# A change to a kernel

A Trainium2 kernel in Tile for eight cores. Each change is traced through the code before it is run; then its result is given, and at the end why.

## The inputs

From the reference program:

~~~python
D_MODEL = 2048
BATCH = 1
SEQ = 256
DEPTH = 1
ATT_WIDTH = D_MODEL // 2
ATT_HEAD_DIM = 64
ATT_HEADS = ATT_WIDTH // ATT_HEAD_DIM
ATT_KV_HEADS = 4
ATT_KV_WIDTH = ATT_KV_HEADS * ATT_HEAD_DIM
WINDOW = 128
ATT_BLOCK = 128
ML_WIDTH = D_MODEL // 2
ML_HEADS = 4
ML_HEAD_DIM = ML_WIDTH // ML_HEADS
ML_CHUNK = 64
CONV_WIDTH = 4
F_BIAS_LO = 3.0
F_BIAS_HI = 6.0
N_BRANCHES = 2
PEER_HEADS = 8
N_KEYS = 128
N_EXPERTS = N_KEYS * N_KEYS
PEER_KEY_DIM = 128
PEER_TOPK_HALF = 16
PEER_TOPK = 16
PEER_TOKEN_BLOCK = 128
EPS = 1e-6
NEG_INF = -1e30
IN_SIZES = (ATT_WIDTH, ATT_KV_WIDTH, ATT_KV_WIDTH,
            ML_WIDTH, ML_WIDTH, ML_WIDTH, ML_WIDTH, ML_HEADS, ML_HEADS,
            N_BRANCHES * D_MODEL)
IN_WIDTH = sum(IN_SIZES)
F_OFFSET = ATT_WIDTH + 2 * ATT_KV_WIDTH + 4 * ML_WIDTH + ML_HEADS
kernel_name = "hybrid_swa_mlstm_peer_block"
_drawn_inputs = setup_float32
def setup_float32(seed: int = 0) -> dict:
    key = jax.random.key(0)
    ks = jax.random.split(key, 20)
    f32 = jnp.float32
    def nrm(k, shape, scale):
        return jax.random.normal(k, shape, f32) * scale
    Dp = DEPTH
    b_in = nrm(ks[3], (Dp, IN_WIDTH), 0.02)
    b_in = b_in.at[:, F_OFFSET:F_OFFSET + ML_HEADS].add(jnp.linspace(F_BIAS_LO, F_BIAS_HI, ML_HEADS))
    return {
        "x": nrm(ks[0], (BATCH, SEQ, D_MODEL), 1.0),
        "norm_mix_g": 1.0 + nrm(ks[1], (Dp, D_MODEL), 0.02),
        "w_in": nrm(ks[2], (Dp, D_MODEL, IN_WIDTH), D_MODEL ** -0.5),
        "b_in": b_in,
        "conv_w": nrm(ks[4], (Dp, CONV_WIDTH, 2 * ML_WIDTH), CONV_WIDTH ** -0.5),
        "conv_b": nrm(ks[5], (Dp, 2 * ML_WIDTH), 0.02),
        "q_norm_g": 1.0 + nrm(ks[6], (Dp, ATT_HEAD_DIM), 0.02),
        "k_norm_g": 1.0 + nrm(ks[7], (Dp, ATT_HEAD_DIM), 0.02),
        "sinks": nrm(ks[8], (Dp, ATT_HEADS), 0.5),
        "ml_norm_g": 1.0 + nrm(ks[9], (Dp, ML_WIDTH), 0.02),
        "w_proj_att": nrm(ks[10], (Dp, ATT_WIDTH, D_MODEL), ATT_WIDTH ** -0.5),
        "w_proj_ml": nrm(ks[11], (Dp, ML_WIDTH, D_MODEL), ML_WIDTH ** -0.5),
        "w_out": nrm(ks[12], (Dp, D_MODEL, D_MODEL), D_MODEL ** -0.5),
        "norm_ffn_g": 1.0 + nrm(ks[13], (Dp, D_MODEL), 0.02),
        "w_peer_q": nrm(ks[14], (Dp, D_MODEL, PEER_HEADS * 2 * PEER_KEY_DIM), D_MODEL ** -0.5),
        "peer_keys": nrm(ks[15], (Dp, PEER_HEADS, 2, N_KEYS, PEER_KEY_DIM), PEER_KEY_DIM ** -0.5),
        "peer_u": nrm(ks[16], (Dp, N_EXPERTS, D_MODEL), D_MODEL ** -0.5),
        "peer_v": nrm(ks[17], (Dp, N_EXPERTS, D_MODEL), PEER_HEADS ** -0.5),
    }
def setup_float32(seed=0):
    import zlib
    import numpy as np
    out = dict(_drawn_inputs(seed))
    spreads = {}
    factors = {'norm_mix_g': 2.693,
     'conv_b': 36.402,
     'q_norm_g': 6.733,
     'k_norm_g': 6.597,
     'sinks': 143.628,
     'ml_norm_g': 15.082,
     'norm_ffn_g': 13.741}
    for name, (base, spread) in spreads.items():
        noise = np.random.default_rng([zlib.crc32(name.encode()), seed]).standard_normal(out[name].shape)
        drawn = base * np.exp(spread * noise) if base else spread * noise
        out[name] = __import__('jax').numpy.asarray(drawn.astype(out[name].dtype))
    for name, factor in factors.items():
        out[name] = (out[name] * factor).astype(out[name].dtype)
    return out
def setup_inputs():
    return {k: jnp.asarray(v).astype(jnp.bfloat16) for k, v in setup_float32(0).items()}
~~~

## The kernel

This version passes the check below. Parts that the changes do not touch are left out, as marked.

~~~python
import numpy as np
import concourse.bass as bass
import concourse.tile as tile
from concourse import mybir
F32 = mybir.dt.float32
F16 = mybir.dt.float16
BF = mybir.dt.bfloat16
U32 = mybir.dt.uint32
A = mybir.AluOpType
ACT = mybir.ActivationFunctionType
AX = mybir.AxisListType
EIGHT = ("core_a", "core_b", "hbm")
GROUPS = [list(range(8))]
EPS = 1e-6
# ... lines 15 to 28 left out
def kernel(tc: tile.TileContext, ins: dict, outs: list) -> None:
    nc = tc.nc
    V, S, G, T, D = nc.vector, nc.scalar, nc.gpsimd, nc.tensor, nc.sync
# ... lines 32 to 34 left out
    b_in = ins["b_in"]
    pid = D.partition_id()
    head = pid // 2
    S_pid = S.partition_id()
    S_head = S_pid // 2
# ... lines 40 to 48 left out
    ET = mybir.EngineType
# ... lines 50 to 54 left out
    ):
        def sb(shape, dt, name, tag=None):
            return kp.tile(shape, dt, name=name, tag=tag or name)
        def bank(name):
            return pm.tile([128, 512], F32, name=name, tag="bank")
        identb = sb([128, 128], BF, "identb")
        identh = sb([128, 128], F16, "identh")
        identf = sb([128, 128], F32, "identf")
# ... lines 63 to 68 left out
        G.affine_select(out=trif[:, 0:128], in_=trif[:, 0:128], pattern=[[1, 128]], compare_op=A.is_ge,
                        fill=0.0, base=0, channel_multiplier=-1)
        mbig = sb([128, 256], F32, "mbig")
        G.memset(mbig[:], 0.0)
        G.affine_select(out=mbig[:, 0:128], in_=mbig[:, 0:128], pattern=[[1, 128]], compare_op=A.is_ge,
                        fill=1e30, base=0, channel_multiplier=-1)
        mattn = sb([128, 2, 256], BF, "mattn")
        G.memset(mattn[:], 0.0)
        for h in range(2):
            G.affine_select(out=mattn[:, h, 0:128], in_=mattn[:, h, 0:128], pattern=[[1, 128]],
                            compare_op=A.is_gt, fill=NEG, base=0, channel_multiplier=-1)
            G.affine_select(out=mattn[:, h, 128:256], in_=mattn[:, h, 128:256], pattern=[[-1, 128]],
                            compare_op=A.is_ge, fill=NEG, base=0, channel_multiplier=1)
        onesh = sb([128, 128], F16, "onesh")
        G.memset(onesh[:], 1.0)
        onesb = sb([128, 128], BF, "onesb")
        G.memset(onesb[:], 1.0)
        onesf = sb([128, 128], F32, "onesf")
        G.memset(onesf[:], 1.0)
        iota2 = sb([128, 128, 2], F16, "iota2")
        G.iota(iota2[:], pattern=[[1, 128], [0, 2]], base=0, channel_multiplier=0,
               allow_small_or_imprecise_dtypes=True)
        iota16 = sb([128, 16], F16, "iota16")
        G.iota(iota16[:], pattern=[[1, 16]], base=0, channel_multiplier=0,
               allow_small_or_imprecise_dtypes=True)
        phalf = sb([128, 8], F32, "phalf")
        G.memset(phalf[:], -0.5)
        uT = [sb([128, 16, 128], BF, f"uT{e}") for e in range(16)]
        xownT = sb([128, 2, 256], BF, "xownT")
        sbc = sb([128, 256], F32, "sbc")
        scol = sb([128, 2], F32, "scol")
        r1 = sb([128, 2], F32, "r1")
        x2 = sb([128, 2, 256], F32, "x2")
        x2hi = sb([128, 2, 256], BF, "x2hi")
        x2lo = sb([128, 2, 256], BF, "x2lo")
        keysT = sb([128, 2, 128], BF, "keysT")
        li2 = sb([128, 16, 2], F16, "li2")
        pcol = sb([128, 48], F32, "pcol")
        wq_p = sb([128, 16, 256], BF, "wq_p", "wq_Am")
        yall = sb([128, 8, 516], F16, "yall", "y_WA")
        early = tc.sbuf_pool(name="early", bufs=1)
        ep = early.__enter__()
        def se(shape, dt, name, tag=None):
            return ep.tile(shape, dt, name=name, tag=tag or name)
        def after(inst, gate):
            if gate is not None:
                tc.add_manual_dep(inst.ins, gate.ins.name,
                                  mybir.DependencyInfo(mybir.DependencyClass.Sync, mybir.DependencyReason.DATA),
                                  reason="paced load")
        def wload(dst, c0, n):
            return D.dma_start(out=dst, in_=w_in[:, bass.ds(c0, n)].rearrange("(k p) c -> p k c", p=128))
        def u_load(e, gate=None):
            after(D.dma_start(out=uT[e][:].rearrange("p k f -> p (k f)"),
# ... lines 122 to 128 stand in the diff
                    V.tensor_copy(uT[e][:, 0:8, :], ps[:])
                else:
                    S.copy(uT[e][:, 8:16, :], ps[:])
        ms = tc.manual_schedule(engines={ET.PE, ET.Activation, ET.SP})
        ms.__enter__()
# ... lines 134 to 175 stand in the diff
        D.dma_start(out=gqk[:, 1, :], in_=ins["k_norm_g"][0:1, :].partition_broadcast(128))
        snk_b = se([128, 2], BF, "snk_b")
        D.dma_start(out=snk_b[:], in_=ins["sinks"][0:1, :].partition_broadcast(128))
        tab = se([128, 26], F32, "tab")
        D.dma_start(out=tab[:], in_=tab_d[bass.ds(pid, 1), :].partition_broadcast(128))
        sel = tab[:, 0:8]
# ... lines 182 to 220 stand in the diff
        def qk_proj(m):
            w = wmq if m < 2 else wmk
            ps = bank("qkps")
            for k in range(16):
                T.matmul(ps[:, 0:256], lhsT=w[:, k, (m % 2) * 128:(m % 2 + 1) * 128], rhs=xT[:, k, :],
                         start=k == 0, stop=k == 15)
            S.activation(xpre[:, m, 3:259], ps[:, 0:256], ACT.Identity, bias=pcol[:, 20 + m:21 + m])
        def qk_conv(m):
            pc = bank("cvps")
            for i in range(4):
                T.matmul(pc[:, 0:256], lhsT=diag[:, m * 4 + i, :], rhs=xpre[:, m, i:i + 256], start=i == 0, stop=i == 3)
            S.activation(qkT[:, m, :], pc[:, 0:256], ACT.Silu, bias=pcol[:, 16 + m:17 + m])
# ... lines 233 to 239 left out
        wg0 = se([128, 16, 256], BF, "wg0", "w_a")
        wg1 = se([128, 16, 256], BF, "wg1", "w_b")
        qd = se([128, 2, 128], F16, "qd")
        kd = se([128, 2, 2, 128], F16, "kd")
        G.memset(kd[:], 0.0)
# ... lines 245 to 254 left out
        V.tensor_scalar(out=gqs[:], in0=gqk[:, 0, :], scalar1=0.125, scalar2=None, op0=A.mult)
# ... lines 256 to 258 left out
        def att_proj(t):
            ps = bank("atps")
            T.matmul(ps[:, 0:264], lhsT=onesb[:], rhs=brow[:, 0:264], start=True, stop=False)
            for k in range(16):
                T.matmul(ps[:, 0:264], lhsT=xT[:, k, t * 128:(t + 1) * 128], rhs=wat[:, k, :], start=False, stop=k == 15)
            V.tensor_tensor(out=ift[:, t, :], in0=ps[:, 256:264], in1=sel, op=A.mult)
            V.tensor_reduce(out=iff[:, t, :], in_=ift[:, t, :].rearrange("p (a b) -> p a b", b=4), axis=AX.X, op=A.add)
            S.activation(sq3[:, t, :], ps[:, 0:192], ACT.Square, scale=0.125)
            V.tensor_reduce(out=ss3[:, t, :], in_=sq3[:, t, :].rearrange("p (h d) -> p h d", d=64), axis=AX.X, op=A.add)
            V.tensor_scalar(out=ss3[:, t, :], in0=ss3[:, t, :], scalar1=EPS, scalar2=None, op0=A.add)
            G.tensor_tensor(out=rr3[:, t, :], in0=ss3[:, t, :], in1=phalf[:, 0:3], op=A.pow)
            S.copy(va[:, t, :], ps[:, 192:256])
# ... lines 271 to 276 left out
        def mv_proj(t):
            ps = bank("mvps")
            T.matmul(ps[:, 0:256], lhsT=onesb[:], rhs=brow[:, 264:520], start=True, stop=False)
            for k in range(16):
                T.matmul(ps[:, 0:256], lhsT=xT[:, k, t * 128:(t + 1) * 128], rhs=wmv[:, k, :], start=False, stop=k == 15)
            S.copy(vm[:, t, :], ps[:, 0:256])
        att_proj(0)
        qk_conv(1)
        att_proj(1)
# ... lines 286 to 302 stand in the diff
        wou = se([128, 16, 256], BF, "wou", "w_d")
        D.dma_start(out=wpa, in_=ins["w_proj_att"][0].rearrange("(k p) c -> p k c", p=128))
        D.dma_start(out=wpm, in_=ins["w_proj_ml"][0].rearrange("(k p) c -> p k c", p=128))
        D.dma_start(out=wou[:], in_=ins["w_out"][0].rearrange("(k p) c -> p k c", p=128))
        xown = se([128, 2, 256], BF, "xown")
# ... lines 308 to 315 stand in the diff
        lfb = se([128, 2, 128], F32, "lfb", "t1_lfb")
        nlb = se([128, 2, 128], F32, "nlb", "t1_nlb")
        for t in range(2):
            V.tensor_scalar(out=ibc[:, t, :], in0=onesf[:], scalar1=iff[:, t, 0:1], scalar2=None, op0=A.mult)
            V.tensor_scalar(out=lfb[:, t, :], in0=onesf[:], scalar1=lf[:, t:t + 1], scalar2=None, op0=A.mult)
            V.tensor_scalar(out=nlb[:, t, :], in0=onesf[:], scalar1=lf[:, t:t + 1], scalar2=-1.0, op0=A.mult, op1=A.mult)
        pF = bank("pF")
# ... lines 323 to 326 left out
        T.matmul(pF[:, 256:384], lhsT=ibc[:, 0, :], rhs=identf[:], start=False, stop=False)
        T.matmul(pF[:, 384:512], lhsT=ibc[:, 1, :], rhs=identf[:], start=False, stop=True)
# ... lines 329 to 332 left out
        S.copy(Fb[:], pF[:, 0:256])
        V.tensor_tensor_scan(out=cb[:], data0=ab[:], data1=ab[:], initial=-3e38, op0=A.max, op1=A.max)
        acol = se([128, 2], F32, "acol")
        atmp = se([128, 128], F32, "atmp")
        for t in range(2):
            V.tensor_tensor(out=atmp[:], in0=ab[:, t * 128:(t + 1) * 128], in1=identf[:], op=A.mult)
            V.tensor_reduce(out=acol[:, t:t + 1], in_=atmp[:], axis=AX.X, op=A.add)
        Dm = se([128, 384], F32, "Dm")
# ... lines 341 to 346 stand in the diff
        S.activation(em[:], em[:], ACT.Exp, scale=-1.0)
        qT = se([128, 256], F16, "qT")
        kT = se([128, 2, 256], F16, "kT")
        for t in range(2):
            ps = pt.tile([128, 3, 128], F16, name="qkt", tag="tp")
            T.transpose(ps[:, 0, :], qd[:, t, :], identh[:])
            for h in range(2):
                T.transpose(ps[:, 1 + h, :], kd[:, t, h, :], identh[:])
            V.tensor_copy(qT[:, t * 128:(t + 1) * 128], ps[:, 0, :])
            V.tensor_copy(kT[:, :, t * 128:(t + 1) * 128], ps[:, 1:3, :])
        pS = bank("pS")
# ... lines 358 to 362 left out
        V.scalar_tensor_tensor(out=Sc[:], in0=pS[:, 0:384], scalar=1.0 / 16.0, in1=Dm[:], op0=A.mult, op1=A.mult)
        pn = [se([128, 2, 256], F16, f"pn{t}") for t in range(2)]
        def att_soft(t):
            nk = 128 if t == 0 else 256
            mo = 128 if t == 0 else 0
            ps = bank("sps")
            for h in range(2):
                o_ = ps[:, h * nk:(h + 1) * nk]
                T.matmul(o_, lhsT=identb[:], rhs=mattn[:, h, mo:256], start=True, stop=False)
# ... lines 372 to 381 left out
            for h in range(2):
                S.activation(pe_[:, h, 0:nk], ps[:, h * nk:(h + 1) * nk], ACT.Exp, bias=mx[:, h:h + 1], accum_out=z[:, h:h + 1])
            S.activation(es[:], es[:], ACT.Exp)
            V.tensor_tensor(out=z[:], in0=z[:], in1=es[:], op=A.add)
            V.reciprocal(z[:], z[:])
            for h in range(2):
# ... lines 388 to 400 stand in the diff
            T.matmul(pN[:, h * 256 + 128:(h + 1) * 256], lhsT=vm[:, 1, h * 128:(h + 1) * 128], rhs=Sc[:, 256:384], start=False, stop=True)
        sqn = se([128, 512], BF, "sqn")
        S.activation(sqn[:], pN[:], ACT.Square)
        hn = se([128, 256], F32, "hn", "t1_lfb")
        hn2 = se([128, 256], F32, "hn2", "t1_nlb")
        V.tensor_scalar(out=hn[:], in0=pN[:, 0:256], scalar1=hsel[:, 0:1], scalar2=None, op0=A.mult)
        V.scalar_tensor_tensor(out=hn2[:], in0=pN[:, 256:512], scalar=hsel[:, 1:2], in1=hn[:], op0=A.mult, op1=A.add)
        send1 = se([128, 2, 256], F16, "send1")
        pav = bank("pav")
        def att_out(t):
            nkt = 1 + t
            pT_ps = pt.tile([128, 4, 128], F16, name="pT_ps", tag="tp")
            pT = se([128, 4, 128], F16, f"pT{t}")
            for h in range(2):
                for j in range(nkt):
                    T.transpose(pT_ps[:, h * nkt + j, :], pn[t][:, h, j * 128:(j + 1) * 128], identh[:])
            V.tensor_copy(pT[:, 0:2 * nkt, :], pT_ps[:, 0:2 * nkt, :])
            return pT
        def att_av(t, pT):
            nkt = 1 + t
            for h in range(2):
                for j in range(nkt):
                    T.matmul(pav[h * 64:(h + 1) * 64, t * 128:(t + 1) * 128], lhsT=va[:, j, :], rhs=pT[:, h * nkt + j, :],
# ... lines 424 to 429 stand in the diff
        T.matmul(pD[:, 256:512], lhsT=onesb[:], rhs=sqn[:, 0:256], start=True, stop=False)
        T.matmul(pD[:, 256:512], lhsT=onesb[:], rhs=sqn[:, 256:512], start=False, stop=True)
# ... lines 432 to 434 left out
        V.tensor_tensor(out=dd[:], in0=dd[:], in1=em[:], op=A.max)
        V.scalar_tensor_tensor(out=dd[:], in0=dd[:], scalar=EPS, in1=dd[:], op0=A.mult, op1=A.mult)
        V.scalar_tensor_tensor(out=R[:], in0=pD[:, 256:512], scalar=1.0 / 256.0, in1=dd[:], op0=A.mult, op1=A.add)
        V.tensor_scalar(out=R[:], in0=R[:], scalar1=1e-18, scalar2=1e18, op0=A.max, op1=A.min)
        S.activation(R[:], R[:], ACT.Ln)
        V.scalar_tensor_tensor(out=R[:], in0=R[:], scalar=0.5, in1=so[:], op0=A.mult, op1=A.add)
        S.activation(R[:], R[:], ACT.Exp, scale=-1.0)
        V.scalar_tensor_tensor(out=send1[:, 1, :], in0=hn2[:], scalar=pcol[:, 29:30], in1=R[:], op0=A.mult, op1=A.mult)
        att_av(1, pT1)
        att_av(0, pT0)
        V.tensor_copy(send1[:, 0, :], pav[:, 0:256])
        e1 = se([128, 8, 2, 256], F16, "e1", "x_e1")
# ... lines 447 to 453 stand in the diff
            ps = bank("gps")
# ... lines 455 to 460 stand in the diff
                T.transpose(pxo[:, m * 2 + t, :], xown[:, t, m * 128:(m + 1) * 128], identb[:])
        V.tensor_copy(xownT[:].rearrange("p m (t q) -> p (m t) q", t=2), pxo[:])
        pkT = pt.tile([128, 2, 128], BF, name="pkT", tag="tp")
        for c in range(2):
            T.transpose(pkT[:, c, :], keys[:, c, :], identb[:])
        V.tensor_copy(keysT[:], pkT[:])
        sd = se([128, 2], F32, "sd")
        V.tensor_scalar(out=sd[:], in0=r1[:], scalar1=1.0, scalar2=None, op0=A.add)
        V.reciprocal(sd[:], sd[:])
        V.tensor_tensor(out=scol[:], in0=sd[:], in1=r1[:], op=A.mult)
        psb = bank("psb")
        sdg = se([128, 2, 128], F32, "sdg")
        for t in range(2):
            V.tensor_scalar(out=sdg[:, t, :], in0=identf[:], scalar1=scol[:, t:t + 1], scalar2=None, op0=A.mult)
            T.matmul(psb[:, t * 128:(t + 1) * 128], lhsT=onesf[:], rhs=sdg[:, t, :], start=True, stop=True)
        V.tensor_copy(sbc[:], psb[:, 0:256])
        pA = bank("pA")
        pM = bank("pM")
        gate = None
        for m in range(2):
            for k in range(8):
                g_ = T.matmul(pA[:, m * 256:(m + 1) * 256], lhsT=wpa[:, k, m * 128:(m + 1) * 128], rhs=e1[:, k, 0, :], start=k == 0, stop=k == 7)
# ... lines 483 to 491 stand in the diff
        for m in range(2):
            V.scalar_tensor_tensor(out=mg1[:, m * 256:(m + 1) * 256], in0=gt[:, m, :], scalar=1.0, in1=pA[:, m * 256:(m + 1) * 256],
                                   op0=A.add, op1=A.mult)
            V.scalar_tensor_tensor(out=mg2[:, m * 256:(m + 1) * 256], in0=gt[:, 2 + m, :], scalar=1.0, in1=pM[:, m * 256:(m + 1) * 256],
                                   op0=A.add, op1=A.mult)
            V.tensor_tensor(out=send2[:, m, :], in0=mg1[:, m * 256:(m + 1) * 256], in1=mg2[:, m * 256:(m + 1) * 256], op=A.add)
        e2 = se([128, 8, 2, 256], F16, "e2", "x_e2")
# ... lines 499 to 505 stand in the diff
        for m in range(2):
            for k in range(16):
# ... lines 508 to 518 stand in the diff
        for m in range(2):
            V.scalar_tensor_tensor(out=x2[:, m, :], in0=pO2[:, m * 256:(m + 1) * 256], scalar=0.5, in1=xownT[:, m, :], op0=A.mult, op1=A.add)
# ... lines 521 to 527 stand in the diff
                T.matmul(pq[:, t:t + 1], lhsT=sqz[:, m, t * 128:(t + 1) * 128], rhs=onesh[:, 0:1], start=m == 0, stop=m == 1)
        V.tensor_scalar(out=send3[:, 512:514], in0=pq[:, 0:2], scalar1=1.0 / 256.0, scalar2=None, op0=A.mult)
        V.scalar_tensor_tensor(out=send3[:, 514:516], in0=pq[:, 0:2], scalar=1.0 / 256.0, in1=send3[:, 512:514],
                               op0=A.mult, op1=A.subtract)
        V.tensor_copy(x2hi[:], x2[:])
        V.tensor_tensor(out=x2lo[:], in0=x2[:], in1=x2hi[:], op=A.subtract)
# ... lines 534 to 541 stand in the diff
        lp = late.__enter__()
        bpool = tc.sbuf_pool(name="bpool", bufs=2)
        bp = bpool.__enter__()
        def sl(shape, dt, name, tag=None):
            return lp.tile(shape, dt, name=name, tag=tag or name)
# ... lines 547 to 552 stand in the diff
        ss4 = sl([128, 4], F32, "ss4")
        V.tensor_reduce(out=ss4[:], in_=yall[:, :, 512:516].rearrange("p r t -> p t r"), axis=AX.X, op=A.add)
        V.tensor_tensor(out=ss2[:], in0=ss4[:, 0:2], in1=ss4[:, 2:4], op=A.add)
# ... lines 556 to 595 stand in the diff
        tif = sl([128, 4, 16], F16, "tif")
        cand = sl([128, 2, 256], F32, "cand")
        cand2 = sl([128, 2, 256], F32, "cand2")
        cv = sl([128, 2, 16], F32, "cv")
        cp = sl([128, 2, 16], U32, "cp")
        pau = sl([128, 2, 2, 16], U32, "pau")
        paf = sl([128, 2, 2, 16], F16, "paf")
        pk = sl([128, 2, 3, 16], F16, "pk")
        eq = sl([128, 16, 16], F16, "eq")
# ... lines 605 to 610 stand in the diff
                V.max(tv[:, a, 0:8], sc[:, a, :])
                V.max_index(ti[:, a, 0:8], tv[:, a, 0:8], sc[:, a, :])
                V.match_replace(sc2[:, a, :], tv[:, a, 0:8], sc[:, a, :], -3e38)
                V.max(tv[:, a, 8:16], sc2[:, a, :])
                V.max_index(ti[:, a, 8:16], tv[:, a, 8:16], sc2[:, a, :])
            V.tensor_copy(tif[:, 2 * t:2 * t + 2, :], ti[:, 2 * t:2 * t + 2, :])
            V.tensor_tensor(out=cand[:, t, :].rearrange("p (a b) -> p a b", b=16),
                            in0=tv[:, 2 * t, :].unsqueeze(2).to_broadcast([128, 16, 16]),
                            in1=tv[:, 2 * t + 1, :].unsqueeze(1).to_broadcast([128, 16, 16]), op=A.add)
            V.max(cv[:, t, 0:8], cand[:, t, :])
            V.max_index(cp[:, t, 0:8], cv[:, t, 0:8], cand[:, t, :])
# ... lines 622 to 630 stand in the diff
            for c in range(2):
                V.tensor_tensor(out=eq[:], in0=paf[:, t, c, :].unsqueeze(2).to_broadcast([128, 16, 16]),
                                in1=iota16[:].unsqueeze(1).to_broadcast([128, 16, 16]), op=A.is_equal)
# ... lines 634 to 639 stand in the diff
            ppk = pt.tile([16, 3, 128], F16, name="ppk", tag="tp")
# ... lines 641 to 651 stand in the diff
            a_ = Am[:, t * 64:(t + 1) * 64, :, :]
# ... lines 653 to 658 left out
        def w_piece(q):
            t, qq = q // 4, q % 4
            if qq == 0:
                am_build(t)
                Wt[t] = sb([128, 16, 128], F16, f"Wt{t}", f"uT{t}")
            Bm = bp.tile([128, 16, 128, 2], F16, name="Bm", tag="Bm")
            V.tensor_tensor(out=Bm[:], in0=iota2[:].unsqueeze(1).to_broadcast([128, 16, 128, 2]),
                            in1=ijg[t][:, 1, qq * 32:(qq + 1) * 32].rearrange("p (a b) -> p a b", b=2).unsqueeze(2).to_broadcast([128, 16, 128, 2]),
                            op=A.is_equal)
            pw = pu.tile([128, 512], F32, name="pw", tag="up")
            for tt in range(32):
                T.matmul(pw[:, tt * 16:(tt + 1) * 16], lhsT=Bm[:, tt // 2, :, tt % 2], rhs=Am[:, q * 16 + tt // 2, :, tt % 2],
                         start=True, stop=True)
# ... lines 672 to 705 stand in the diff
        fin = [sl([128, 256], BF, f"fin{t}") for t in range(2)]
        fall = [sb([128, 8, 256], BF, f"fall{t}", f"uT{8 + t}") for t in range(2)]
        def down(t, d4):
            ps = bank("ops")
            for j in range(4):
                d = d4 * 4 + j
                for i in range(16):
                    T.matmul(ps[:, j * 128:(j + 1) * 128], lhsT=vt[:, i, d * 128:(d + 1) * 128], rhs=WA[t][:, i, :],
                             start=i == 0, stop=i == 15)
            V.tensor_copy(oT[t][:, d4 * 4:d4 * 4 + 2, :].rearrange("p a f -> p (a f)"), ps[:, 0:256])
            S.copy(oT[t][:, d4 * 4 + 2:d4 * 4 + 4, :].rearrange("p a f -> p (a f)"), ps[:, 256:512])
# ... lines 717 to 721 left out
        def finish(t):
            ps = bank("fps")
            for m in range(2):
                o_ = ps[:, m * 128:(m + 1) * 128]
                T.matmul(o_, lhsT=x2hi[:, m, t * 128:(t + 1) * 128], rhs=identb[:], start=True, stop=False)
                T.matmul(o_, lhsT=x2lo[:, m, t * 128:(t + 1) * 128], rhs=identb[:], start=False, stop=False)
                for r in range(8):
                    T.matmul(o_, lhsT=oR[t][:, r, m * 128:(m + 1) * 128], rhs=identb[:], start=False, stop=r == 7)
            V.tensor_copy(fin[t][:], ps[:, 0:256])
            with tc.collective(replica_groups=GROUPS, shared_outs=[fall[t][:]], sems=1) as cc:
# ... lines 732 to 749 stand in the diff
        bpool.__exit__(None, None, None)
        late.__exit__(None, None, None)
~~~

## The check

Each version is built for the chip and then run in the instruction-level simulator with its race detector on. The run must end, and the outputs must be finite and agree with the reference within bounds. A version can fail by a data race, a semaphore race, a deadlock, NaN or inf, wrong values, a read of memory that it has not written, or a refusal by the build. The simulator fills memory that was never written with NaN and refuses most reads of bytes that still belong to an earlier tile. Tile gives a tile its slot at its first write; tiles of one tag take their slots in the order in which the code first writes them, while other ready work may be reordered; a deadlock over slots is found when the kernel is built.

## Change 1, to the kernel above

~~~diff
--- before.py
+++ after.py
@@ -122,7 +122,7 @@
                               in_=ins["peer_u"][0, e * 128:(e + 1) * 128, :]), gate)
         def u_flip(e):
             for hf in range(2):
-                ps = pu.tile([128, 8, 128], BF, name="ups", tag="up")
+                ps = (pu if hf == 0 else pm).tile([128, 8, 128], BF, name="ups", tag="up" if hf == 0 else "bank")
                 for k in range(8):
                     T.transpose(ps[:, k, :], uT[e][:, hf * 8 + k, :], identb[:])
                 if hf == 0:
@@ -134,42 +134,42 @@
         xt = se([128, 2, 2048], BF, "xt", "x_e1")
         for t in range(2):
             D.dma_start(out=xt[:, t, :], in_=x[t * 128:(t + 1) * 128, :])
-        prow = se([128, 128], BF, "prow")
-        G.memset(prow[:], 0.0)
+        prow = se([48, 128], BF, "prow")
+        cw = ins["conv_w"][0]
+        def bload(q, hd, j, n, c0):
+            q.dma_start(out=prow[j:j + n, :], in_=b_in[0, bass.ds(c0, n * 128)].rearrange("(k p) -> k p", p=128))
         S.dma_start(out=prow[32:48, :], in_=ins["norm_mix_g"][0].rearrange("(k p) -> k p", p=128))
-        cw = ins["conv_w"][0]
-        for j, base in ((0, 0), (1, 1024)):
-            for m in range(2):
-                S.dma_start(out=prow[j * 8 + m * 4:j * 8 + m * 4 + 4, :], in_=cw[:, bass.ds(base + m * 128 + S_head * 256, 128)])
-        for j, base in ((0, 0), (1, 1024)):
-            S.dma_start(out=prow[16 + 2 * j:18 + 2 * j, :],
-                        in_=ins["conv_b"][0, bass.ds(base + S_head * 256, 256)].rearrange("(k p) -> k p", p=128))
-        def bload(j, n, c0):
-            S.dma_start(out=prow[j:j + n, :], in_=b_in[0, bass.ds(c0, n * 128)].rearrange("(k p) -> k p", p=128))
-        bload(20, 2, 1536 + S_head * 256)
-        bload(22, 2, 2560 + S_head * 256)
-        bload(24, 1, 4608 + S_pid * 128)
-        bload(25, 2, 5640 + S_pid * 256)
-        bload(27, 2, 7688 + S_pid * 256)
-        S.dma_start(out=prow[29:30, :], in_=ins["ml_norm_g"][0:1, :])
-        S.dma_start(out=prow[30:32, :], in_=ins["norm_ffn_g"][0].rearrange("(k p) -> k p", p=128))
+        for j, base in ((1, 1024), (0, 0)):
+            S.dma_start(out=prow[j * 8:j * 8 + 8, :].rearrange("(t m) p -> t m p", m=2),
+                        in_=cw[:, bass.ds(base + S_head * 256, 256)].rearrange("t (m p) -> t m p", p=128))
+        bload(S, S_head, 22, 2, 2560 + S_head * 256)
+        bload(S, S_head, 20, 2, 1536 + S_head * 256)
+        S.preload_act_table_set("silu_and_others")
         wat = se([128, 16, 264], BF, "wat", "w_d")
         wmk = se([128, 16, 256], BF, "wmk", "w_a")
         wmq = se([128, 16, 256], BF, "wmq", "w_b")
         wmv = se([128, 16, 256], BF, "wmv", "w_c")
         wo = se([128, 16, 128], BF, "wo")
         wload(wmk[:], 2560 + head * 256, 256)
+        for j, base in ((0, 0), (1, 1024)):
+            D.dma_start(out=prow[16 + 2 * j:18 + 2 * j, :],
+                        in_=ins["conv_b"][0, bass.ds(base + head * 256, 256)].rearrange("(k p) -> k p", p=128))
+        bload(D, head, 24, 1, 4608 + pid * 128)
+        bload(D, head, 25, 2, 5640 + pid * 256)
+        bload(D, head, 27, 2, 7688 + pid * 256)
+        D.dma_start(out=prow[29:30, :], in_=ins["ml_norm_g"][0:1, :])
+        D.dma_start(out=prow[30:32, :], in_=ins["norm_ffn_g"][0].rearrange("(k p) -> k p", p=128))
         wload(wmq[:], 1536 + head * 256, 256)
         wload(wat[:, :, 0:128], pid * 128, 128)
+        wload(wat[:, :, 128:192], 1024 + head * 64, 64)
+        wload(wat[:, :, 192:256], 1280 + head * 64, 64)
+        wload(wat[:, :, 256:264], 5632, 8)
         brow = se([128, 520], BF, "brow")
         G.memset(brow[:], 0.0)
         D.dma_start(out=brow[0:1, 256:264], in_=b_in[0:1, 5632:5640])
         D.dma_start(out=brow[0:1, 0:128], in_=b_in[0:1, bass.ds(pid * 128, 128)])
         D.dma_start(out=brow[0:1, 128:192], in_=b_in[0:1, bass.ds(1024 + head * 64, 64)])
         D.dma_start(out=brow[0:1, 192:256], in_=b_in[0:1, bass.ds(1280 + head * 64, 64)])
-        wload(wat[:, :, 128:192], 1024 + head * 64, 64)
-        wload(wat[:, :, 192:256], 1280 + head * 64, 64)
-        wload(wat[:, :, 256:264], 5632, 8)
         D.dma_start(out=brow[0:1, 264:520], in_=b_in[0:1, bass.ds(3584 + head * 256, 256)])
         gqk = se([128, 2, 64], BF, "gqk")
         D.dma_start(out=gqk[:, 0, :], in_=ins["q_norm_g"][0:1, :].partition_broadcast(128))
@@ -182,39 +182,44 @@
         hsel = tab[:, 8:10]
         wload(wmv[:], 3584 + head * 256, 256)
         wload(wo[:], 4608 + pid * 128, 128)
-        for e in range(3):
-            u_load(e)
+        u_load(0)
+        u_load(1)
         xn = se([128, 2, 2048], F16, "xn", "x_e2")
-        ssx = se([128, 2], F32, "ssx")
-        for t in range(2):
-            S.activation(xn[:, t, :], xt[:, t, :], ACT.Square, scale=2048.0 ** -0.5, accum_out=ssx[:, t:t + 1])
-            V.tensor_scalar(out=ssx[:, t:t + 1], in0=ssx[:, t:t + 1], scalar1=EPS, scalar2=None, op0=A.add)
-            G.tensor_tensor(out=r1[:, t:t + 1], in0=ssx[:, t:t + 1], in1=phalf[:, 0:1], op=A.pow)
+        ssx = se([128, 2, 2], F32, "ssx")
+        ssv = se([128, 2], F32, "ssv")
+        for t in range(2):
+            S.activation(xn[:, t, 0:1024], xt[:, t, 0:1024], ACT.Square, scale=2048.0 ** -0.5, accum_out=ssx[:, t, 0:1])
+            V.scalar_tensor_tensor(out=xn[:, t, 1024:2048], in0=xt[:, t, 1024:2048], scalar=1.0 / 2048.0, in1=xt[:, t, 1024:2048],
+                                   op0=A.mult, op1=A.mult, accum_out=ssx[:, t, 1:2])
+            V.scalar_tensor_tensor(out=ssv[:, t:t + 1], in0=ssx[:, t, 0:1], scalar=EPS, in1=ssx[:, t, 1:2], op0=A.add, op1=A.add)
+            G.tensor_tensor(out=r1[:, t:t + 1], in0=ssv[:, t:t + 1], in1=phalf[:, 0:1], op=A.pow)
             V.tensor_scalar(out=xn[:, t, :], in0=xt[:, t, :], scalar1=r1[:, t:t + 1], scalar2=None, op0=A.mult)
         pps = pt.tile([128, 48], BF, name="pps", tag="tp")
-        T.transpose(pps[:], prow[0:48, :], identb[0:48, 0:48])
-        V.tensor_copy(pcol[:], pps[:])
-        gmix = pcol[:, 32:48]
+        xT = se([128, 16, 256], F16, "xT")
+        xps = [pm.tile([128, 4, 256], F16, name="xps", tag="bank") for kq in range(4)]
+        for t in range(2):
+            for kq in range(4):
+                for k4 in range(4):
+                    k = kq * 4 + k4
+                    T.transpose(xps[kq][:, k4, t * 128:(t + 1) * 128], xn[:, t, k * 128:(k + 1) * 128], identh[:])
+            if t == 0:
+                T.transpose(pps[:], prow[:], identb[0:48, 0:48])
+                V.tensor_copy(pcol[:], pps[:])
+                gmix = pcol[:, 32:48]
+        for kq in range(4):
+            for k4 in range(4):
+                k = kq * 4 + k4
+                if k4 % 2 == 0:
+                    S.activation(xT[:, k, :], xps[kq][:, k4, :], ACT.Copy, scale=gmix[:, k:k + 1])
+                else:
+                    V.tensor_scalar(out=xT[:, k, :], in0=xps[kq][:, k4, :], scalar1=gmix[:, k:k + 1], scalar2=None, op0=A.mult)
         diag = se([128, 16, 128], BF, "diag")
         for m in (2, 3, 0, 1):
             for i in range(4):
-                c0 = (m // 2) * 8 + (m % 2) * 4 + i
+                c0 = (m // 2) * 8 + i * 2 + m % 2
                 V.tensor_scalar(out=diag[:, m * 4 + i, :], in0=identb[:], scalar1=pcol[:, c0:c0 + 1], scalar2=None, op0=A.mult)
         gbh = se([128, 4], F32, "gbh")
         V.tensor_scalar(out=gbh[:], in0=pcol[:, 25:29], scalar1=0.5, scalar2=None, op0=A.mult)
-        xT = se([128, 16, 256], F16, "xT")
-        for kq in range(4):
-            ps = pt.tile([128, 4, 256], F16, name="xps", tag="tp")
-            for t in range(2):
-                for k4 in range(4):
-                    k = kq * 4 + k4
-                    T.transpose(ps[:, k4, t * 128:(t + 1) * 128], xn[:, t, k * 128:(k + 1) * 128], identh[:])
-            for k4 in range(4):
-                k = kq * 4 + k4
-                if k4 % 2 == 0:
-                    S.activation(xT[:, k, :], ps[:, k4, :], ACT.Copy, scale=gmix[:, k:k + 1])
-                else:
-                    V.tensor_scalar(out=xT[:, k, :], in0=ps[:, k4, :], scalar1=gmix[:, k:k + 1], scalar2=None, op0=A.mult)
         xpre = se([128, 4, 260], F16, "xpre", "t2_2")
         V.memset(xpre[:, :, 0:3], 0.0)
         qkT = se([128, 4, 256], F16, "qkT")
@@ -286,17 +291,15 @@
         nf = se([128, 2], F32, "nf")
         lf = se([128, 2], F32, "lf")
         mf = se([128, 2], F32, "mf")
-        dum = se([128, 2], F32, "dum")
         V.scalar_tensor_tensor(out=nf[:], in0=iff[:, :, 1], scalar=-1.0, in1=iff[:, :, 1], op0=A.mult, op1=A.min)
-        S.activation(dum[:], onesf[:, 0:2], ACT.Ln)
+        S.preload_act_table_set("natural_log_exp_and_others")
         S.activation(nf[:], nf[:], ACT.Exp)
         S.activation(nf[:], nf[:], ACT.Ln, bias=1.0)
         mv_proj(0)
-        mv_proj(1)
         wload(wg0[:], 5640 + pid * 256, 256)
         wload(wg1[:], 7688 + pid * 256, 256)
-        for e in range(3, 6):
-            u_load(e)
+        u_load(2)
+        u_load(3)
         wpam = se([128, 16, 256], BF, "wpam", "w_c")
         wpa = wpam[:, 0:8, :]
         wpm = wpam[:, 8:16, :]
@@ -308,8 +311,10 @@
         D.dma_start(out=xown[:], in_=x[:, bass.ds(pid * 256, 256)].rearrange("(t p) c -> p t c", p=128))
         keys = se([128, 2, 128], BF, "keys")
         D.dma_start(out=keys[:], in_=ins["peer_keys"][0, 0].rearrange("c n k -> n c k"))
-        u_load(6)
-        u_load(7)
+        for e in range(4, 8):
+            u_load(e)
+        D.dma_start(out=wq_p[:], in_=ins["w_peer_q"][0].rearrange("(k p) c -> p k c", p=128))
+        u_load(8)
         V.tensor_scalar(out=mf[:], in0=iff[:, :, 1], scalar1=0.0, scalar2=None, op0=A.min)
         V.tensor_tensor(out=lf[:], in0=mf[:], in1=nf[:], op=A.subtract)
         ibc = se([128, 2, 128], F32, "ibc", "t1_ibc")
@@ -341,6 +346,7 @@
         V.scalar_tensor_tensor(out=Dm[:, 0:256], in0=cb[:], scalar=acol[:, 0:1], in1=mbig[:], op0=A.subtract, op1=A.max)
         V.scalar_tensor_tensor(out=Dm[:, 256:384], in0=cb[:, 128:256], scalar=acol[:, 1:2], in1=mbig[:, 0:128],
                                op0=A.subtract, op1=A.max)
+        mv_proj(1)
         S.activation(Dm[:], Dm[:], ACT.Exp, scale=-1.0)
         em = se([128, 256], F32, "em")
         V.tensor_tensor(out=em[:], in0=Fb[:], in1=cb[:], op=A.add)
@@ -388,13 +394,6 @@
                 V.tensor_scalar(out=pn[t][:, h, 0:nk], in0=pe_[:, h, 0:nk], scalar1=z[:, h:h + 1], scalar2=None, op0=A.mult)
         att_soft(1)
         att_soft(0)
-        pO = bank("pO")
-        for k in range(16):
-            T.matmul(pO[:, 0:256], lhsT=wo[:, k, :], rhs=xT[:, k, :], start=k == 0, stop=k == 15)
-        so = se([128, 256], F32, "so", "t1_ibc")
-        V.tensor_scalar(out=so[:], in0=pO[:, 0:256], scalar1=pcol[:, 24:25], scalar2=-40.0, op0=A.add, op1=A.max)
-        S.activation(so[:], so[:], ACT.Exp, scale=-1.0)
-        S.activation(so[:], so[:], ACT.Ln, bias=1.0)
         pN = bank("pN")
         for h in range(2):
             T.matmul(pN[:, h * 256:(h + 1) * 256], lhsT=vm[:, 0, h * 128:(h + 1) * 128], rhs=Sc[:, 0:256], start=True, stop=False)
@@ -424,6 +423,13 @@
                              start=j == 0, stop=j == nkt - 1)
         pT1 = att_out(1)
         pT0 = att_out(0)
+        pO = bank("pO")
+        for k in range(16):
+            T.matmul(pO[:, 0:256], lhsT=wo[:, k, :], rhs=xT[:, k, :], start=k == 0, stop=k == 15)
+        so = se([128, 256], F32, "so", "t1_ibc")
+        V.tensor_scalar(out=so[:], in0=pO[:, 0:256], scalar1=pcol[:, 24:25], scalar2=-40.0, op0=A.add, op1=A.max)
+        S.activation(so[:], so[:], ACT.Exp, scale=-1.0)
+        S.activation(so[:], so[:], ACT.Ln, bias=1.0)
         pD = bank("pD")
         T.matmul(pD[:, 0:256], lhsT=onesh[:], rhs=Sc[:, 0:256], start=True, stop=False)
         T.matmul(pD[:, 128:256], lhsT=onesh[:], rhs=Sc[:, 256:384], start=False, stop=True)
@@ -447,7 +453,7 @@
         with tc.collective(replica_groups=GROUPS, shared_outs=[e1[:]], sems=1) as cc:
             n = cc.remote_dma_broadcast_einops(e1[:], send1[:], remote_sem=cc.sems[0], repeat="R p a f -> S p R a f")
             cc.wait_inc(cc.sems[0], n, acquire=[e1[:]])
-        S.activation(dum[:], onesf[:, 0:2], ACT.Gelu)
+        S.preload_act_table_set("gelu_and_others")
         gt = se([128, 4, 256], F16, "gt")
         for j in range(4):
             w = wg0 if j < 2 else wg1
@@ -455,6 +461,8 @@
             for k in range(16):
                 T.matmul(ps[:, 0:256], lhsT=w[:, k, (j % 2) * 128:(j % 2 + 1) * 128], rhs=xT[:, k, :], start=k == 0, stop=k == 15)
             S.activation(gt[:, j, :], ps[:, 0:256], ACT.Tanh, bias=gbh[:, j:j + 1], scale=0.5)
+        for e in range(4):
+            u_flip(e)
         pxo = pt.tile([128, 4, 128], BF, name="pxo", tag="tp")
         for m in range(2):
             for t in range(2):
@@ -483,9 +491,9 @@
                 gate = gate or g_
             for k in range(8):
                 T.matmul(pM[:, m * 256:(m + 1) * 256], lhsT=wpm[:, k, m * 128:(m + 1) * 128], rhs=e1[:, k, 1, :], start=k == 0, stop=k == 7)
-        u_load(8, gate)
-        u_load(9)
+        u_load(9, gate)
         u_load(10)
+        u_load(11)
         mg1 = se([128, 512], F32, "mg1", "t2_0")
         mg2 = se([128, 512], F32, "mg2", "t2_1")
         send2 = se([128, 2, 256], F16, "send2")
@@ -499,7 +507,7 @@
         with tc.collective(replica_groups=GROUPS, shared_outs=[e2[:]], sems=1) as cc:
             n = cc.remote_dma_broadcast_einops(e2[:], send2[:], remote_sem=cc.sems[0], repeat="R p a f -> S p R a f")
             cc.wait_inc(cc.sems[0], n, acquire=[e2[:]])
-        for e in range(5):
+        for e in range(4, 8):
             u_flip(e)
         pO2 = bank("pO2")
         gate = None
@@ -508,11 +516,10 @@
                 g_ = T.matmul(pO2[:, m * 256:(m + 1) * 256], lhsT=wou[:, k, m * 128:(m + 1) * 128], rhs=e2[:, k // 2, k % 2, :],
                               start=k == 0, stop=k == 15)
                 gate = gate or g_
-        u_load(11, gate)
-        u_load(12)
+        u_load(12, gate)
         u_load(13)
         u_load(14)
-        after(D.dma_start(out=wq_p[:], in_=ins["w_peer_q"][0].rearrange("(k p) c -> p k c", p=128)), None)
+        u_load(15)
         zt = se([128, 2, 256], F32, "zt", "t2_2")
         send3 = se([128, 516], F16, "send3")
         sqz = se([128, 2, 256], F16, "sqz")
@@ -521,7 +528,7 @@
             V.tensor_tensor(out=zt[:, m, :], in0=x2[:, m, :], in1=sbc[:], op=A.mult)
             S.activation(sqz[:, m, :], zt[:, m, :], ACT.Square)
             V.tensor_scalar(out=send3[:, m * 256:(m + 1) * 256], in0=zt[:, m, :], scalar1=pcol[:, 30 + m:31 + m], scalar2=None, op0=A.mult)
-        u_flip(5)
+        u_flip(8)
         pq = bank("pq")
         for t in range(2):
             for m in range(2):
@@ -534,8 +541,7 @@
         with tc.collective(replica_groups=GROUPS, shared_outs=[yall[:]], sems=1) as cc:
             n = cc.remote_dma_broadcast_einops(yall[:], send3[:], remote_sem=cc.sems[0], repeat="R p f -> S p R f")
             cc.wait_inc(cc.sems[0], n, acquire=[yall[:]])
-        u_load(15)
-        for e in range(6, 12):
+        for e in range(9, 16):
             u_flip(e)
         early.__exit__(None, None, None)
         late = tc.sbuf_pool(name="late", bufs=1)
@@ -547,6 +553,9 @@
         vt = sl([128, 16, 2048], BF, "vt")
         def v_load(i, gate=None):
             after(D.dma_start(out=vt[:, i, :], in_=ins["peer_v"][0, i * 128:(i + 1) * 128, :]), gate)
+        ms.__exit__(None, None, None)
+        ms = tc.manual_schedule(engines={ET.PE, ET.Activation, ET.SP, ET.DVE})
+        ms.__enter__()
         ss2 = sl([128, 2], F32, "ss2")
         r2 = sl([128, 2], F32, "r2")
         se2 = sl([128, 2], F32, "se2")
@@ -556,40 +565,41 @@
         V.scalar_tensor_tensor(out=se2[:], in0=scol[:], scalar=EPS, in1=scol[:], op0=A.mult, op1=A.mult)
         V.scalar_tensor_tensor(out=ss2[:], in0=ss2[:], scalar=1.0 / 8.0, in1=se2[:], op0=A.mult, op1=A.add)
         G.tensor_tensor(out=r2[:], in0=ss2[:], in1=phalf[:, 0:2], op=A.pow)
+        r2h = sl([128, 2], F32, "r2h")
+        V.tensor_scalar(out=r2h[:], in0=r2[:], scalar1=0.5, scalar2=None, op0=A.mult)
+        rdg = sl([128, 2, 128], F32, "rdg")
+        prb = bank("prb")
+        for t in range(2):
+            V.tensor_scalar(out=rdg[:, t, :], in0=identf[:], scalar1=r2[:, t:t + 1], scalar2=None, op0=A.mult)
         pqp = bank("pqp")
+        qpT = sl([128, 2, 256], F16, "qpT")
         gate = None
         for c in range(2):
             for k in range(16):
                 g_ = T.matmul(pqp[:, c * 256:(c + 1) * 256], lhsT=wq_p[:, k, c * 128:(c + 1) * 128],
                               rhs=yall[:, k // 2, (k % 2) * 256:(k % 2 + 1) * 256], start=k == 0, stop=k == 15)
                 gate = gate or g_
+            S.copy(qpT[:, c, :], pqp[:, c * 256:(c + 1) * 256])
+            if c == 0:
+                for t in range(2):
+                    T.matmul(prb[:, t * 128:(t + 1) * 128], lhsT=onesf[:], rhs=rdg[:, t, :], start=True, stop=True)
         v_load(0, gate)
         v_load(1)
         v_load(2)
-        qpT = sl([128, 2, 256], F16, "qpT")
-        S.copy(qpT[:, 0, :], pqp[:, 0:256])
-        S.copy(qpT[:, 1, :], pqp[:, 256:512])
-        rdg = sl([128, 2, 128], F32, "rdg")
-        prb = bank("prb")
-        for t in range(2):
-            V.tensor_scalar(out=rdg[:, t, :], in0=identf[:], scalar1=r2[:, t:t + 1], scalar2=None, op0=A.mult)
-            T.matmul(prb[:, t * 128:(t + 1) * 128], lhsT=onesf[:], rhs=rdg[:, t, :], start=True, stop=True)
         rbc = sl([128, 256], F16, "rbc")
         V.tensor_copy(rbc[:], prb[:, 0:256])
         xs = sl([128, 8, 2, 256], F16, "xs", "xs_oT")
         for r in range(8):
             V.tensor_tensor(out=xs[:, r, :, :], in0=yall[:, r, 0:512].rearrange("p (m f) -> p m f", m=2),
                             in1=rbc[:].unsqueeze(1).to_broadcast([128, 2, 256]), op=A.mult)
-        u_flip(12)
-        psc = bank("psc")
+        def scores():
+            psc = bank("psc")
+            for t in range(2):
+                for c in range(2):
+                    T.matmul(psc[:, (t * 2 + c) * 128:(t * 2 + c + 1) * 128], lhsT=qpT[:, c, t * 128:(t + 1) * 128],
+                             rhs=keysT[:, c, :], start=True, stop=True)
+            S.copy(sc[:].rearrange("p a n -> p (a n)"), psc[:])
         sc = sl([128, 4, 128], F32, "sc")
-        for t in range(2):
-            for c in range(2):
-                T.matmul(psc[:, (t * 2 + c) * 128:(t * 2 + c + 1) * 128], lhsT=qpT[:, c, t * 128:(t + 1) * 128],
-                         rhs=keysT[:, c, :], start=True, stop=True)
-        S.copy(sc[:].rearrange("p a n -> p (a n)"), psc[:])
-        for e in range(13, 16):
-            u_flip(e)
         tv = sl([128, 4, 16], F32, "tv")
         ti = sl([128, 4, 16], U32, "ti")
         sc2 = sl([128, 4, 128], F32, "sc2")
@@ -605,6 +615,7 @@
         nmx = sl([128, 2], F32, "nmx")
         zg = sl([128, 2], F32, "zg")
         ge = sl([128, 2, 16], F32, "ge")
+        gd = sl([128, 2, 16], F32, "gd")
         ijg = [sl([128, 3, 128], F16, f"ijg{t}") for t in range(2)]
         def topk(t):
             for a in (2 * t, 2 * t + 1):
@@ -622,9 +633,8 @@
             V.match_replace(cand2[:, t, :], cv[:, t, 0:8], cand[:, t, :], -3e38)
             V.max(cv[:, t, 8:16], cand2[:, t, :])
             V.max_index(cp[:, t, 8:16], cv[:, t, 8:16], cand2[:, t, :])
-            V.scalar_tensor_tensor(out=nmx[:, t:t + 1], in0=cv[:, t, 0:1], scalar=-1.0, in1=r2[:, t:t + 1], op0=A.mult, op1=A.mult)
-            S.activation(ge[:, t, :], cv[:, t, :], ACT.Exp, bias=nmx[:, t:t + 1], scale=r2[:, t:t + 1], accum_out=zg[:, t:t + 1])
-            S.activation(dum2[:], onesf[:, 0:2], ACT.Gelu)
+            V.scalar_tensor_tensor(out=nmx[:, t:t + 1], in0=cv[:, t, 0:1], scalar=-1.0, in1=r2h[:, t:t + 1], op0=A.mult, op1=A.mult)
+            S.activation(ge[:, t, :], cv[:, t, :], ACT.Tanh, bias=nmx[:, t:t + 1], scale=r2h[:, t:t + 1])
             V.tensor_scalar(out=pau[:, t, 0, :], in0=cp[:, t, :], scalar1=4, scalar2=None, op0=A.logical_shift_right)
             V.tensor_scalar(out=pau[:, t, 1, :], in0=cp[:, t, :], scalar1=15, scalar2=None, op0=A.bitwise_and)
             V.tensor_copy(paf[:, t, :, :], pau[:, t, :, :])
@@ -634,6 +644,10 @@
                 V.tensor_tensor(out=eq[:], in0=eq[:], in1=tif[:, 2 * t + c, :].unsqueeze(1).to_broadcast([128, 16, 16]), op=A.mult)
                 with nc.allow_low_precision(reason="a sum with one nonzero integer below 128"):
                     V.tensor_reduce(out=pk[:, t, c, :], in_=eq[:], axis=AX.X, op=A.add)
+            V.tensor_scalar(out=gd[:, t, :], in0=ge[:, t, :], scalar1=-1.0, scalar2=1.0, op0=A.mult, op1=A.add)
+            V.reciprocal(gd[:, t, :], gd[:, t, :])
+            V.scalar_tensor_tensor(out=ge[:, t, :], in0=ge[:, t, :], scalar=1.0, in1=gd[:, t, :], op0=A.add, op1=A.mult,
+                                   accum_out=zg[:, t:t + 1])
             V.reciprocal(zg[:, t:t + 1], zg[:, t:t + 1])
             V.tensor_scalar(out=pk[:, t, 2, :], in0=ge[:, t, :], scalar1=zg[:, t:t + 1], scalar2=None, op0=A.mult)
         def route(t):
@@ -641,11 +655,10 @@
             for c in range(3):
                 T.transpose(ppk[:, c, :], pk[:, t, c, :], identh[:])
             send4 = sl([16, 3, 128], F16, f"send4{t}")
-            V.tensor_copy(send4[:], ppk[:])
+            S.copy(send4[:], ppk[:])
             with tc.collective(replica_groups=GROUPS, shared_outs=[ijg[t][:]], sems=1) as cc:
                 n = cc.remote_dma_broadcast_einops(ijg[t][:], send4[:], remote_sem=cc.sems[0], repeat="R p a f -> S (R p) a f")
                 cc.wait_inc(cc.sems[0], n, acquire=[ijg[t][:]])
-        dum2 = sl([128, 2], F32, "dum2")
         Am = sb([128, 128, 16, 2], F16, "Am", "wq_Am")
         act = sl([128, 16, 256], F16, "act", "act_oR")
         def am_build(t):
@@ -672,34 +685,28 @@
             S.copy(Wt[t][:, :, qq * 32:(qq + 1) * 32], pw[:].rearrange("p (t i) -> p i t", i=16))
         Wt = [None, None]
         WA = [None, None]
-        for i2 in range(8):
-            ps = bank("aps")
+        ps = None
+        for i in range(16):
+            if i % 2 == 0:
+                ps = bank("aps")
             gate = None
-            for j in range(2):
-                i = i2 * 2 + j
-                for k in range(16):
-                    g_ = T.matmul(ps[:, j * 256:(j + 1) * 256], lhsT=uT[i][:, k, :], rhs=xs[:, k // 2, k % 2, :],
-                                  start=k == 0, stop=k == 15)
-                    gate = gate or g_
-            if i2 < 7:
-                v_load(3 + 2 * i2, gate)
-                if i2 < 6:
-                    v_load(4 + 2 * i2)
-            S.activation(act[:, i2 * 2:i2 * 2 + 2, :].rearrange("p a f -> p (a f)"), ps[:], ACT.Gelu)
-            if i2 == 0:
-                topk(0)
-            if i2 == 2:
+            for k in range(16):
+                g_ = T.matmul(ps[:, (i % 2) * 256:(i % 2 + 1) * 256], lhsT=uT[i][:, k, :], rhs=xs[:, k // 2, k % 2, :],
+                              start=k == 0, stop=k == 15)
+                gate = gate or g_
+                if i == 0 and k == 13:
+                    scores()
+                    topk(0)
+            if i < 13:
+                v_load(3 + i, gate)
+            S.activation(act[:, i, :], ps[:, (i % 2) * 256:(i % 2 + 1) * 256], ACT.Gelu)
+            if i == 3:
                 route(0)
                 topk(1)
-            if i2 == 4:
+            if i == 7:
                 route(1)
-            if i2 == 5:
-                w_piece(0)
-            if i2 == 6:
-                w_piece(1)
-            if i2 == 7:
-                w_piece(2)
-                w_piece(3)
+            if 9 <= i <= 12:
+                w_piece(i - 9)
         WA = [sb([128, 16, 128], F16, f"WA{t}", f"uT{2 + t}") for t in range(2)]
         oT = [sb([128, 16, 128], BF, f"oT{t}", f"uT{4 + t}") for t in range(2)]
         oR = [sb([128, 8, 256], BF, f"oR{t}", f"uT{6 + t}") for t in range(2)]
@@ -732,18 +739,26 @@
                 n = cc.remote_dma_broadcast_einops(fall[t][:], fin[t][:], remote_sem=cc.sems[0], repeat="R p f -> S p R f")
                 cc.wait_inc(cc.sems[0], n, acquire=[fall[t][:]])
             D.dma_start(out=out[0, t * 128:(t + 1) * 128, :].rearrange("p (r c) -> p r c", r=8), in_=fall[t][:])
-        for i2 in range(8):
-            V.tensor_tensor(out=WA[0][:, 2 * i2:2 * i2 + 2, :], in0=Wt[0][:, 2 * i2:2 * i2 + 2, :],
-                            in1=act[:, 2 * i2:2 * i2 + 2, 0:128], op=A.mult)
-        for d4 in range(4):
-            down(0, d4)
-            w_piece(4 + d4)
+        def mix(t, a, b):
+            V.tensor_tensor(out=WA[t][:, a:b, :], in0=Wt[t][:, a:b, :], in1=act[:, a:b, t * 128:(t + 1) * 128], op=A.mult)
+        w_piece(4)
+        mix(0, 0, 12)
+        w_piece(5)
+        mix(0, 12, 14)
+        mix(0, 14, 16)
+        down(0, 0)
+        w_piece(6)
+        down(0, 1)
+        w_piece(7)
+        mix(1, 0, 16)
+        down(0, 2)
+        down(0, 3)
         exchange(0)
-        V.tensor_tensor(out=WA[1][:], in0=Wt[1][:], in1=act[:, :, 128:256], op=A.mult)
-        for d4 in range(4):
-            down(1, d4)
-            if d4 == 1:
-                finish(0)
+        down(1, 0)
+        down(1, 1)
+        finish(0)
+        down(1, 2)
+        down(1, 3)
         exchange(1)
         finish(1)
         ms.__exit__(None, None, None)
~~~

### Trace

1. Hunks in order.
   - u_flip: `hf == 1` goes to `pm`, tag "bank".
   - prow: shape [48,128], memset gone, conv_w rows t-major, loads split over S and D.
   - wat pieces are loaded before brow.
   - x norm: `ssx` becomes [128,2,2], `ssv` is new, half the squares go to V.
   - Four `xps` are held in "bank"; `c0` is renumbered.
   - `dum` gives way to `preload_act_table_set`.
   - mv_proj(1) moves after Dm; the pO/so block moves after att_out.
   - wq_p load moves up; u_load and u_flip are redistributed.
   - A second manual schedule adds DVE.
   - prb goes between the pqp halves; scores() goes inside i == 0.
   - Softmax through Tanh with `r2h`, `gd`; send4 copied by S.
   - Main loop per i; w_piece, mix and down reordered.

2. u_flip: [128,8,128] BF is 8·128·2 = 2048 bytes, the same as [128,512] F32. S.copy frees the bank tile and ACT reaches it in program order. V copies uT slices 0:8 and S slices 8:16, after their transposes. Closed.

3. prow without memset: are all 48 rows written? j=0: 0..7; j=1: 8..15; conv_b: 16..17, 18..19; bload: 20..21, 22..23, 24, 25..26, 27..28; ml_norm 29; ffn 30..31; norm_mix 32..47. The count is 48, with no overlap. `T.transpose(pps[:], prow[:], identb[0:48, 0:48])` gives [128,48], as allocated. The `hd` argument is unused; S loads take S_head and D loads take head or pid, each register on its own queue.

4. conv_w address: `prow[j * 8:j * 8 + 8, :].rearrange("(t m) p -> t m p", m=2)` has SBUF dims t (2 rows, 4), m (1 row, 2), p. Does a non-leading dim step partitions? Yes as written. The Trainium skill's page on DMA says such an SBUF-side pattern builds but mis-addresses on the chip, as only dim 0 carries the partition. Taken literally, m=1 would land past the prow row, and rows 1, 3, 5, 7 would stay unwritten and be read by the transpose. Against that, t and m are dense and in order: step 2 rows × 4 and 1 row × 2 fold into one dim of 8 rows, unlike the page's `p k f` example. Whether the builder folds it, and whether the simulator walks it flat, is not printed. This stays open as a risk.

5. Index match: row = j·8 + t·2 + m. `c0 = (m // 2) * 8 + i * 2 + m % 2`: m=2, i=0 gives 8; m=3, i=2 gives 13; m=1, i=3 gives 7. These agree with the layout, given flat addressing.

6. Norm: ACT sums (x·2048^-0.5)² over 0:1024; V sums x·x/2048 over 1024:2048; `ssv` = s0 + EPS + s1, the old mean plus EPS. xn is then overwritten whole by `V.tensor_scalar(out=xn[:, t, :]`, tracked as a write after both. ssx and ssv are written before being read.

7. xps: at t=0, kq 0..3 first-write four bank tiles, and none is released until t=1 ends. That needs four slots of tag "bank"; the pool's bufs lie in left-out lines 50 to 54. Each is 4·256·2 = 2048 bytes, one bank. pps sits in "tp", so pps does not compete. gmix is bound at t == 0 before the evacuation loop. S and V read one bank, which Tile orders. Nothing printed shows fewer than four slots.

8. mv_proj(1) after the wpa load: wpam shares "w_c" with wmv, so `D.dma_start(out=wpa` waits for mv_proj(1) on PE. Does PE before mv_proj(1) need anything SP issues later? SP then holds wpm, wou, xown, keys, u 4..8 and wq_p. PE before it runs mv_proj(0) and pF from iff and lf, whose inputs were loaded earlier. ACT before it holds nf and Fb, likewise. wmv is not overwritten before its last read. No printed cycle.

9. so block: `so` reuses "t1_ibc"; ibc's last printed readers are the pF matmuls, earlier on PE. so is written before `in1=so[:]`. First bank writes run pN, pO, pD, pav; pN is released by sqn, hn and hn2, pO by V's first op.

10. u loads: 0,1; 2,3; 4..7; 8; 9..11; 12..15, sixteen in all. Flips: 0..3; 4..7; 8; 9..15. Each flip follows its load in code. u_load(9, gate) waits for a pA matmul, and PE's earlier flips need only 0..3. u_load(12, gate) waits for pO2, whose predecessors are flips 4..7. No cycle. wq_p is the first tile of "wq_Am", so moving it up waits on nothing; Am comes after pqp.

11. pqp: ACT copies half 0 before PE writes half 1 of the same bank; Tile serialises the pair. The second half's start clears bits, not data, and group 0 is complete. prb matmuls wait for rdg (DVE), r2 (Pool) and yall, none behind that PE position.

12. DVE in order: rbc, xs, topk(0). scores() writes psc at k == 13 while the aps group is open; psc is a separate tile and thus a separate bank, so the aps bits survive. ACT order is qpT0, qpT1, sc copy, Tanh(0), Gelu(0). Tanh(0) waits for `nmx`; DVE needs only sc for that. PE at i=1 waits for Gelu(0) on the shared bank, and DVE's topk needs no PE work past scores. It progresses. sc is allocated before scores() is called.

13. Softmax: with y = (cv−max)·r2/2, (1+tanh y)/(1−tanh y) = exp(2y). y ≤ 0, so 1−tanh lies in [1,2] and the reciprocal is finite. At saturation 1+tanh is 0, while the maximum gives about 1, so zg ≥ about 1. `accum_out` must be a sum; the norm in step 6 uses it the same way, and the Trainium skill does not give that op's fold. gd and r2h are written before reads.

14. Loop: v_load(3+i) for i 0..12 covers 3..15, with 0..2 before. i=3 runs route(0), topk(1); i=7 route(1); i=9..12 w_piece(0..3). Wt0 takes uT0, last read at i=0; Wt1 takes uT1 after the loop. At i odd, start clears bits while the finished half keeps its data.

15. Tail: mix(0) covers 0..12, 12..14, 14..16 after pieces 0..3; mix(1) comes after piece 7. DVE's oT copy for down(0,0) precedes Bm of piece 6, and PE has down(0,0) before piece 6. WA, oT and oR take uT2 to uT7, read earlier on PE. finish(0) follows exchange(0), whose body is left out. Late space grows by gd and r2h and loses dum2, about 130 bytes.

16. Weighing: the riskiest new access is the conv_w destination of step 4; dense t and m steps plus the matching `c0` suggest it resolves to eight successive rows, but no printed line proves it. Unwritten prow rows would be the first failure if it does not; four bank slots for xps come second. No certain fault follows, so a pass is forecast with that reserve.

Verdict before the run: it passes the check (chance of passing: 66 in 100).

### Result

The version read memory that it had not written, or went out of bounds.

~~~text
concourse.bass_interp.WorkerFailure: Worker process crashed during simulation: 1 (exit code 1), 2 (exit code 1), 3 (exit code 1), 4 (exit code 1), 5 (exit code 1), 6 (exit code 1), 7 (exit code 1), 8 (exit code 1)
Worker 1 raised ValueError: prow_189: access pattern [[256, 4], [1, 256]] at element offset 1024, with 2-byte elements, spans bytes [0, 512) of each partition, counted from the tensor's first byte there, but the tensor's bytes there are [0, 256). On trn2 a run past the end does not wrap into the next partition: it lands on whatever is allocated after the tensor in the same one. Keep the access inside the tensor, or allocate one tensor that covers the whole range
(The other workers' errors are in this exception's `raised`, and on stderr.)
~~~

## Trying a fix

Step 4 found this but left it open. `[[256, 4], [1, 256]]` is t by two rows, with m and p folded into one 512-byte run against 256-byte rows of `prow`; offset 1024 is j = 1. One load per tap, m in dim 0, keeps the `c0` rows.

~~~diff
--- before.py
+++ after.py
@@ -137,10 +137,12 @@
         prow = se([48, 128], BF, "prow")
         cw = ins["conv_w"][0]
+        CONV_TAPS = 4
         def bload(q, hd, j, n, c0):
             q.dma_start(out=prow[j:j + n, :], in_=b_in[0, bass.ds(c0, n * 128)].rearrange("(k p) -> k p", p=128))
         S.dma_start(out=prow[32:48, :], in_=ins["norm_mix_g"][0].rearrange("(k p) -> k p", p=128))
         for j, base in ((1, 1024), (0, 0)):
-            S.dma_start(out=prow[j * 8:j * 8 + 8, :].rearrange("(t m) p -> t m p", m=2),
-                        in_=cw[:, bass.ds(base + S_head * 256, 256)].rearrange("t (m p) -> t m p", p=128))
+            for i in range(CONV_TAPS):
+                S.dma_start(out=prow[j * 8 + i * 2:j * 8 + i * 2 + 2, :],
+                            in_=cw[i, bass.ds(base + S_head * 256, 256)].rearrange("(m p) -> m p", p=128))
         bload(S, S_head, 22, 2, 2560 + S_head * 256)
         bload(S, S_head, 20, 2, 1536 + S_head * 256)
~~~

Each load now writes two whole rows of 128 elements, in the form that the `conv_b` loads use. Eight loads fill rows 0 to 15 once each, so `c0` still matches and the transpose reads no unwritten row. No space is added, only six more transfers on the Activation queue. The build had passed, so slots hold; what the first fault may still hide is a race, or the sum in `accum_out`, in later code. Chance of passing: 74 in 100.

The patched version passed the check.

The run bears out that the fault lay in the merged conv_w loads, of which the message names the one for j = 1, and that nothing hidden behind them fails the check; the patched version was not run on a chip. The patch cures the fault: each destination is two whole rows of `prow`, stepped in dim 0. It gives up the merging of these loads, eight in place of two and four before the change, and keeps the t-major rows that `c0` expects. No other printed load needs mending.

## Why change 1 failed

The rule is on the Trainium skill's DMA page: on the SBUF side the partition comes from dim 0 alone, and later steps run on inside that partition's row. Before the change each conv_w load wrote `prow[j * 8 + m * 4:j * 8 + m * 4 + 4, :]`, stepping partitions in dim 0 only. By that page a chip would be harmed (not run): the odd rows among 0 to 15 unloaded, other bytes of the even partitions overwritten.

The trace in hindsight. Step 4 reached the place and the rule, and worked out the consequence. It then weighed against this that "t and m are dense and in order" and might fold into one dim of 8 rows. That is the wrong pair: the reported pattern merges `m` with `p`. The page's example, an SBUF view `(k p) f -> p k f`, differs in order, but its rule covers any non-leading dim that steps whole partitions.

Step 3's count of 48 written rows rests on the same flat reading: by the rule the conv_w loads leave the odd rows among 0 to 15 unwritten. Step 5's index match held only "given flat addressing"; in the patched version the rows do lie that way. Step 16 called the place the riskiest and still forecast a pass, though a row of 128 elements against a run of 256 was countable from the printed shape and view. It also expected unwritten `prow` rows to be the first failure; the run stopped earlier, at the load's own access past the end of the tensor. Its second risk, four bank slots for `xps`, did not fail: the patched version keeps those tiles and passes.

To carry over. When several row loads into an SBUF tile are merged into one DMA, check that only dim 0 of the SBUF-side view steps partitions, and compare the longest in-partition run with the tile's row bytes.
